# A change to a kernel

A Trainium2 kernel in raw Bass. Each change is traced through the code before it is run; then its result is given, and at the end why.

## The inputs

From the reference program:

~~~python
D_MODEL = 1024
BATCH = 1
SEQ = 512
DEPTH = 2
CHUNK = 64
N_A_LAYERS = DEPTH // 2
N_B_LAYERS = DEPTH - N_A_LAYERS
MIX_WIDTH = D_MODEL
MEM_TOKENS = 256
MEM_HEADS = 4
MEM_WIDTH = D_MODEL // 4
MEM_HEAD_DIM = MEM_WIDTH // MEM_HEADS
A_WIDTH = MIX_WIDTH - MEM_WIDTH
A_HEADS = 4
A_HEAD_DIM = A_WIDTH // A_HEADS
A_CONV = 4
B_HEAD_DIM = 64
B_HEADS = A_WIDTH // B_HEAD_DIM
B_WIDTH = B_HEADS * B_HEAD_DIM
BAND_CHUNKS = 9
BAND = BAND_CHUNKS * CHUNK
KV_PAD = BAND - CHUNK
MAX_REL = 128
REL_SIZE = MAX_REL + CHUNK
D_FF = ((8 * D_MODEL // 3 + 127) // 128) * 128
FFN_CONV = 3
A_IN = 4 * A_WIDTH + 2 * A_HEADS + MEM_WIDTH
B_IN = B_WIDTH + MEM_WIDTH
EPS = 1e-6
DEPTH_2 = 1
QBLOCK = 128
MIX_WIDTH_2 = D_MODEL
DIFF_HEADS = 4
DIFF_DH = 64
DIFF_VD = 2 * DIFF_DH
FOX_HEADS = 8
FOX_DH = 64
ROPE_THETA = 500000.0
ROPE_DIM = DIFF_DH // 4
D_FF_2 = ((8 * D_MODEL // 3 + 255) // 256) * 256
EPS_2 = 1e-5
NEG = -1e30
DIFF_QK_W = DIFF_HEADS * 2 * DIFF_DH
def setup_inputs(seed=0):
    out = dict(first_inputs(seed))
    for name, value in second_inputs(seed + 1).items():
        if name != "x":
            out[name + "_2"] = value
    return out
def setup_inputs(seed=0):
    import zlib
    import numpy as np
    out = dict(_drawn_inputs(seed))
    spreads = {}
    factors = {'a_conv_b': 5.89,
     'ffn_conv_b': 3.694,
     'norm1_g_2': 3.664,
     'lam_q1_2': 198.712,
     'lam_k1_2': 3.925,
     'lam_q2_2': 24.067,
     'subln_g_2': 14.808,
     'norm2_g_2': 4.481,
     'normf_g_2': 23.194,
     'lam_k2_2': 5.022}
    for name, (base, spread) in spreads.items():
        noise = np.random.default_rng([zlib.crc32(name.encode()), seed]).standard_normal(out[name].shape)
        drawn = base * np.exp(spread * noise) if base else spread * noise
        out[name] = __import__('jax').numpy.asarray(drawn.astype(out[name].dtype))
    for name, factor in factors.items():
        out[name] = (out[name] * factor).astype(out[name].dtype)
    return out
~~~

## The kernel

This version passes the check below. Parts that the changes do not touch are left out, as marked.

~~~python
from contextlib import ExitStack
from functools import partial
import numpy as np
import concourse.bass as bass
from concourse import mybir
F32 = mybir.dt.float32
F32R = mybir.dt.float32r
BF16 = mybir.dt.bfloat16
ALU = mybir.AluOpType
ACT = mybir.ActivationFunctionType
AX = mybir.AxisListType
NEG = -1e30
# ... lines 13 to 23 left out
def ffn_plan(up, upo, gate, gateo, down, idx):
    out = []
    for j0, j1, ks in ((0, 6, ((0, 4), (4, 4), (8, 4))), (6, 11, ((12, 4), (16, 3), (19, 3)))):
        for j in range(j0, j1):
            out.append((gate, idx, 0, 8, gateo + 256 * j, 256))
            out.append((up, idx, 0, 8, upo + 256 * j, 256))
        for mg in range(2):
            for k0, nk in ks:
                out.append((down, idx, k0, nk, 512 * mg, 512))
    return out
def plan():
# ... lines 35 to 37 left out
    u += [("a_w_out", 0, 0, 8, 256 * j, 256) for j in range(4)]
    u += ffn_plan("ffn_w_up", 0, "ffn_w_up", DFF, "ffn_w_down", 0)
    u += [("w_kv", None, 0, 8, 256 * j, 256) for j in range(6)]
    u += [("mem_w_kv", 1, 0, 8, 0, 256), ("mem_w_kv", 1, 0, 8, 256, 256)]
    u += [("b_w_in", 0, 0, 8, 256 * j, 256) for j in (3, 0, 1, 2)]
    u += [("b_w_out", 0, 0, 8, 256 * j, 256) for j in range(4)]
    u += ffn_plan("ffn_w_up", 0, "ffn_w_up", DFF, "ffn_w_down", 1)
    u += [("w_in_2", 0, 0, 8, 256 * j, 256) for j in (0, 1)]
    u += [("w_in_2", 0, 0, 8, 2952, 128)]
    u += [("w_in_2", 0, 0, 8, 256 * j, 256) for j in (2, 3, 4, 5, 6, 8, 10, 7, 9, 11)]
    u += [("w_out_2", 0, 0, 8, 256 * j, 256) for j in range(4)]
    u += ffn_plan("w_up_2", 0, "w_gate_2", 0, "w_down_2", 0)
    return u
UNITS = plan()
WOFF = [0]
for _u in UNITS:
    WOFF.append(WOFF[-1] + _u[3] * _u[5])
def columns():
    at, out = 0, {}
    for name, n in [("mix0", 8), ("mix1", 8), ("ffn0", 8), ("ffn1", 8), ("kv", 8), ("final", 8),
                    ("n1", 8), ("n2", 8), ("nf", 8), ("cw", 48), ("cb", 12), ("hg", 6),
# ... lines 59 to 66 left out
def score_order(lay):
    seq = [(x, v[0]) for v in lay for x in (0, 1)]
    at = {t: (L, bi, off) for t, L, bi, off in lay}
    out = []
    for x, t in seq:
        L, bi, off = at[t]
        out.append([x, t, L, (x, bi), off, (x, bi) not in [o[3] for o in out], False])
# ... lines 74 to 76 left out
def pairs_soft(stage):
    ps = []
    def some(kind, n, lay, sink, first):
        for m in range(n):
            ps.append({"kind": kind, "m": m, "lay": lay, "jlay": JF if lay is FULL256 else JL,
                       "sink": (sink, first + m), "p": len(ps), "order": score_order(lay),
# ... lines 83 to 100 left out
OUT_ORDER = {"A": ([6, 7, 0, 1, 2, 3, 5, 4], 5), "B": ([6, 7, 0, 1, 2, 3, 4, 5], 6),
# ... lines 102 to 104 left out
def order():
    steps, done = [], set()
    deferred, waiting, norms, timed = [], [], [], []
    now = {"conv": 0, "unit": 0, "tile": None}
    def put(*x):
        steps.append(x)
    def conv_ahead(end):
        while now["conv"] < min(end, len(UNITS)) and (now["conv"] < NCV or now["conv"] - NCV in done):
            for x in (0, 1):
                put("conv", now["conv"], x)
            now["conv"] += 1
    def take(ahead=2):
        n = now["unit"]
        now["unit"] += 1
        conv_ahead(n + ahead)
        return n
    def run_deferred():
        while deferred:
            put(*deferred.pop(0))
    def sink(*x):
        put(*x)
        if x[0] == "conv_in":
            deferred.append(("silu", x[1], x[2]))
        if x[0] == "gate":
            timed.extend([[1, ("gates_later",)], [2, ("gates_rest",)], [5, ("gate_columns",)], [6, ("m_rows",)]])
        if x[0] == "fg":
            timed.extend([[0, ("fg_later",)], [1, ("fg_rest",)], [3, ("rows",)]])
        if x[0] == "rope":
            deferred.append(("rope_later", x[1], x[2]))
    def tile_done(*x):
        waiting.append(x)
        run_deferred()
        for t in list(timed):
            t[0] -= 1
            if t[0] < 0:
                timed.remove(t)
                put(*t[1])
        if norms:
# ... lines 143 to 148 stand in the diff
    def flush_norms():
        while norms:
            step = norms.pop(0)
            if step:
                put(*step)
    def g_fm(nunits, acts, name, what, N=512, m0=0):
        m = m0
        for _ in range(nunits):
            n = take()
            for c in range(0, UNITS[n][5], 128):
                put("fm", name, m, n, c, acts, N, what)
                now["tile"] = ("lin", name, m)
                if c + 128 >= UNITS[n][5]:
                    done.add(n)
# ... lines 163 to 165 left out
    def g_tm(nunits, acts, name, what, ntt=4, u0=0):
        for un in range(u0, u0 + nunits):
            n = take()
            for t0 in range(0, ntt, 2):
                put("tm", name, t0, un, n, acts, what)
                now["tile"] = ("lin", name, t0, un)
                if t0 + 2 >= ntt:
                    done.add(n)
                tile_done(what, name, t0, un)
                yield
    def fm(*a, **k):
        for _ in g_fm(*a, **k):
            pass
    def tm(*a, **k):
        for _ in g_tm(*a, **k):
            pass
    def fill(gens, n):
        while gens and n > 0:
            try:
                next(gens[0])
                n -= 1
            except StopIteration:
                gens.pop(0)
    def rstd(i, eps):
        norms.extend([None, ("rstd_first", i, eps), ("rstd_second", i)])
    def mem_kv(name, between=None):
        fm(1, "mem" + name, "mk" + name, "mkcp", N=256)
        if between:
# ... lines 194 to 200 stand in the diff
            if before:
                before(p)
            early = p >= 2 and us[p - 2]["kind"] == "diff"
            if p < n:
                put("scores", stage, p)
            if early:
                put("values", stage, p - 2)
                put("od", stage, us[p - 2]["sink"][1], p - 2)
            if p < n:
                for x in (0, 1):
# ... lines 211 to 223 stand in the diff
                put("turn", stage, p - 1, 0)
            fill(gens, second)
            if between:
                between(p)
            if 1 <= p <= n:
                put("turn", stage, p - 1, 1)
            if p < n:
                for x in (0, 1):
                    put("norm_p", stage, p, x)
    opened = []
    def out_first(stage):
        for u in range(2):
            n = take(2 if u == 0 else 1)
            for c in (0, 128):
                put("out_first", stage, 2 * u + c // 128, n, c)
                opened.append((n, c))
                yield
    def out_rest(stage, nrm):
        m = 0
        while opened:
            n, c = opened.pop(0)
            put("out_rest", stage, m, n, c)
            if c:
                done.add(n)
                conv_ahead(n + 3)
            tile_done("res_norm", stage, m, nrm)
            m += 1
        for u in range(2, 4):
            n = take()
            for c in (0, 128):
                put("out_all", stage, m, n, c)
                if c:
                    done.add(n)
                tile_done("res_norm", stage, m, nrm)
                m += 1
    def ffn(i, acts, end):
        put("fence", f"ffn{i}")
        for half, (j0, j1, ks) in enumerate(HALVES):
# ... lines 262 to 267 left out
            for mg in range(2):
                k0 = 0
                for gi, nk in enumerate(ks):
                    n = take()
                    for mi in range(4):
                        put("down", i, half, mg, gi, mi, n, k0, nk)
                        if gi == 2:
                            put("res_ffn", i, half, 4 * mg + mi, hread if half else None)
                    done.add(n)
# ... lines 277 to 283 left out
    now["conv"] = 1
    take()
    put("mk_first", 0)
    done.add(0)
# ... lines 288 to 292 left out
    conv_ahead(4)
# ... lines 294 to 296 left out
    fm(1, "mix0", "gate", "gate")
    fm(1, "mix0", "qmA", "R")
    def qk(j):
        return [g_fm(1, "mix0", "q", "conv_in", m0=2 * j), g_fm(1, "mix0", "k", "conv_in", m0=2 * j)]
    put("lam")
    def vA(j):
        return [g_tm(1, "mix0", "vA", "v", u0=j)]
    gens = qk(0) + vA(0) + qk(1) + vA(1) + qk(2) + vA(2) + [g_fm(3, "mix0", "o", "o")]
    fill(gens, 1)
# ... lines 306 to 313 stand in the diff
            put("m_row", "E", 0)
    soft("A", gens, lambda p: ((1, 2), (2, 1), (1, 2), (1, 0))[p], rows_out)
    put("m_prep", 0)
# ... lines 317 to 320 left out
    put("m_scores", 0)
    put("m_prep", 2)
    fill(gens, 2)
# ... lines 324 to 330 stand in the diff
    put("m_norm", 0)
    put("m_norm", 1)
    for hd in (2, 3):
        put("m_row", "E", hd)
    fill(gens, 1)
    put("m_scores", 2)
# ... lines 337 to 348 stand in the diff
    fill(gens, 99)
    early = [out_first("A")]
    fill(early, 1)
    for t in (3, 5, 4):
        put("gated", t)
    fill(early, 3)
# ... lines 355 to 359 left out
    fm(3, "kv", "kB", "R")
# ... lines 361 to 363 left out
    rd = now["tile"]
    conv_ahead(now["unit"] + 2)
# ... lines 366 to 371 left out
    fm(1, "mix1", "qmB", "R")
    gens = [g_fm(3, "mix1", "qB", "R"), out_first("B")]
    put("fence", "band")
    for h in range(4):
        put("bias", h)
    def next_bias(p):
        if 2 <= p < 6:
            put("bias", 2 * p)
            put("bias", 2 * p + 1)
    soft("B", gens, lambda p: {6: (0, 0), 7: (0, 1), 8: (1, 1), 9: (1, 0)}.get(p, (1, 0)), None, next_bias)
    out_rest("B", "ffn1")
    rstd("ffn1", 60)
# ... lines 384 to 390 stand in the diff
    fm(2, "n1", "dq", "rope")
    fm(1, "n1", "fgate", "fg")
    fm(2, "n1", "dk", "rope")
    for j in range(2):
        for i, _ in enumerate(g_tm(1, "n1", "dv", "v", u0=j)):
            put("x_final", 4 * j + 2 * i)
            put("x_final", 4 * j + 2 * i + 1)
    run_deferred()
    gens = []
    for j in range(2):
        gens += [g_fm(1, "n1", "fq", "R", m0=2 * j), g_fm(1, "n1", "fk", "R", m0=2 * j),
                 g_tm(1, "n1", "fv", "v", u0=j)]
    put("fence", "fox")
# ... lines 404 to 412 stand in the diff
    def between_C(p):
        places.append(p)
        here = places.count(p) - 1
        for step in after_values.get((p, here), []):
            put(*step)
        if 3 <= p < 7 and here == 0:
# ... lines 419 to 425 stand in the diff
    put("sums_first")
    put("keep", 3)
    put("rstd_first", "last", 61)
# ... lines 429 to 431 left out
    return steps
# ... lines 433 to 436 left out
    def mark(self, engine, kind, *name):
        self.n[kind] = self.n.get(kind, 0) + 1
        self.value[(kind,) + name] = self.n[kind]
        self.latest[engine] = (kind, self.n[kind])
        return self.sems.get(kind), 1
    def at(self, kind, *name):
        if not self.sems:
            return None, 0
        return self.sems[kind], self.value[(kind,) + name]
# ... lines 446 to 455 left out
    def wait_ge(self, sem, value):
        if sem is not None and self.passed.get(sem.name, 0) < value:
            self.passed[sem.name] = value
            self.e.wait_ge(sem, value)
class Dry:
    def _(self, *a, **k):
# ... lines 462 to 464 left out
    affine_select = dma_start = then_inc = wait_ge = _
def program(nc, wall, xt, memt, colsd, biasd, consts, rope, out):
    ctx = ExitStack()
    with ctx:
# ... lines 469 to 471 left out
        at = ev.at
# ... lines 473 to 493 left out
        sq = [place(f"sq{i}", [128, 512]) for i in range(2)]
# ... lines 495 to 524 left out
        acc2 = gg = None
        for i in range(3):
            top[0] = base
            if i == 1:
                acc2 = place("acc2", [128, 512])
# ... lines 530 to 550 left out
        bias = [place(f"bias{i}", [128, 512]) for i in range(4)]
        space["B"] = soft_space("B", 1280)
        top[0] = base_C
        dq, dmL = both("dq", [128, 4, 512], "dqr")
# ... lines 555 to 583 left out
        s_bias = [sem(f"bias{i}") for i in range(4)]
        s_first = [sem(f"first{i}") for i in range(3)] + [s_raw[0]]
# ... lines 586 to 645 left out
        def soft_drain(stage, u, key):
# ... lines 647 to 660 left out
        od_diag = [diag, acc]
        def tensor(e):
            w, mark = Lane(e), partial(ev.mark, "pe")
            turns, drained = list(range(8)), [None] * 8
            def bank(name, drain, hold=False):
                b = turns.pop(0)
                if not hold:
                    turns.append(b)
# ... lines 669 to 682 left out
            def sums(b, src, col0, key):
# ... lines 684 to 686 left out
                mm.then_inc(*mark(*key))
            def spread(what, b, before, key, d=diag):
                w.wait_ge(*at("diag", what, 3))
# ... lines 690 to 697 stand in the diff
                    for m in mixed_at(stage, k):
                        w.wait_ge(*at(*m))
                    H, L = mixed(stage, k)
                    for i, (ww, x) in enumerate(((W[0], H), (W[0], L), (W[1], H))):
                        mm = e.matmul(ps[b][:, :], ww[:, k, c:c + 128], x, start=(k == seq[0] and i == 0),
                                      stop=(k == seq[-1] and i == 2))
                mm.then_inc(*mark(*key))
            for what, *a in STEPS:
                if what == "start":
                    b, _ = bank("start", None)
# ... lines 708 to 730 left out
                elif what == "keep":
                    b, _ = bank("keep", None)
# ... lines 733 to 779 left out
                elif what == "rstd_first":
                    if a[0] == "last":
                        b = BANK[("rs", "last")]
                        w.wait_ge(*at("sqA", "last", 7))
                        for i in range(4):
                            mm = e.matmul(ps[b][:, i:i + 1], sq[1][:, i * 128:i * 128 + 128], ones[:, 0:1],
# ... lines 786 to 804 left out
                elif what == "join_first":
# ... lines 806 to 808 left out
                    w.wait_ge(*at("accP", "n1", 7))
                    sums(b, acc, 0, ("sums", "n1"))
                    w.wait_ge(*at("acc2", 7))
                    sums(b, acc2, 4, ("sums", "join"))
# ... lines 813 to 818 stand in the diff
                    b, before = bank("gf", ("gateD", "z"))
                    if before:
                        w.wait_ge(*at(*before))
# ... lines 822 to 832 left out
                elif what == "scores":
# ... lines 834 to 837 left out
                    for x, t, L, key, c, opens, last in u["order"]:
                        if opens:
                            bs[key] = bank(("s", stage, p) + key, soft_drain(stage, u, key))
                    for m in soft_qk_at(u):
                        w.wait_ge(*at(*m))
                    for x, t, L, key, c, opens, last in u["order"]:
                        b, before = bs[key]
# ... lines 845 to 849 left out
                        if last and not masked:
                            mm.then_inc(*mark("scores", stage, p, *key))
                    if masked:
                        for x, t, L, key, c, opens, last in u["order"]:
                            mm = e.matmul(ps[bs[key][0]][:, c + L - 128:c + L], identb, mcaus, start=False, stop=last)
                            if last:
                                mm.then_inc(*mark("scores", stage, p, *key))
                elif what == "turn":
                    stage, p, x = a
                    u = SOFT[stage][p]
                    P, _ = soft_P(u, x)
# ... lines 861 to 893 left out
                elif what == "m_scores":
# ... lines 895 to 899 left out
                    for n in (0, 1):
                        for hd, (j, L, bi, off) in ([(hd, v) for hd in (h0, h0 + 1) for v in JL] if n == 0 else
# ... lines 902 to 905 left out
                            t, r, _ = pieces(hd)[n]
# ... lines 907 to 913 left out
                elif what == "m_values":
                    hd = a[0]
                    P = Pm[hd % 3]
# ... lines 917 to 929 left out
                elif what == "m_sums":
# ... lines 931 to 939 left out
                elif what in ("out_first", "out_rest", "out_all"):
                    stage, m, n, c = a
                    seq, early = OUT_ORDER[stage]
# ... lines 943 to 946 left out
                    if what == "out_first":
                        out_part(stage, b, n, c, seq[:early], ("outa", stage, m))
                    elif what == "out_rest":
                        b = BANK[("out", stage, m)]
# ... lines 951 to 957 stand in the diff
                    i, half, mg, gi, mi, n, k0, nk = a
                    m = 4 * mg + mi
                    W = [x[n % NCV][:, 0:nk * 512].rearrange("p (k c) -> p k c", k=nk) for x in (WH, WL)]
                    if gi == 0:
                        if mi == 0:
                            held = [bank(("down", i, half, 4 * mg + x), ("xf", i, half, 4 * mg + x))
# ... lines 964 to 966 left out
                    b = BANK[("down", i, half, m)]
                    for kx in range(nk):
                        k = k0 + kx
                        w.wait_ge(*at(*weights_at(n, kx)))
                        w.wait_ge(*at("fH", i, half, k))
                        w.wait_ge(*at("fL", i, half, k))
# ... lines 973 to 976 left out
                    mm.then_inc(*mark("down", i, half, mg, gi, mi))
                    FREED[n] = ("down", i, half, mg, gi, mi)
# ... lines 979 to 1012 left out
        def scalar(e):
            w, mark = Lane(e), partial(ev.mark, "act")
            for what, *a in STEPS:
# ... lines 1016 to 1043 left out
                elif what == "mem_part":
                    mr, mH, _, landed = mem_layer[a[0]]
# ... lines 1046 to 1057 left out
                elif what == "square":
# ... lines 1059 to 1061 left out
                    elif mul == "act":
                        if k >= 4:
                            w.wait_ge(*at("accD", "mix0", k - 2))
                        e.activation(sq[k % 2][:, :], X[:, k, :], ACT.Square).then_inc(*mark("sqA", "mix0", k))
# ... lines 1066 to 1091 left out
                elif what == "gates_later":
# ... lines 1093 to 1095 left out
                    e.activation(gt, gt, ACT.Ln, bias=1.0).then_inc(*mark("gateA", "ln"))
# ... lines 1097 to 1135 left out
                elif what == "silu":
                    name, m = a
                    dst, _ = conv_dst[name]
# ... lines 1139 to 1205 left out
                elif what == "m_values":
                    hd = a[0]
                    for n, (t, r, _) in enumerate(pieces(hd)):
# ... lines 1209 to 1220 stand in the diff
                elif what == "gated":
                    t = a[0]
                    w.wait_ge(*at("mgate", t))
                    e.activation(mixH_A[:, t, :], q[:, t, :], ACT.Copy).then_inc(*mark("mxH", t))
                elif what == "res_norm":
# ... lines 1226 to 1231 left out
                    else:
                        for x in SQ_USED.get((st, m), [("accP", st, m - 2)] if m > 2 else []):
                            w.wait_ge(*at(*x))
                        e.activation(sq[m % 2][:, :], X[:, m, :], ACT.Square).then_inc(*mark("sqA", st, m))
                elif what == "g":
# ... lines 1237 to 1244 left out
                    else:
                        e.activation(y[:, :], gq[:, :], ACT.Identity, bias=col(f"fb{i}", m),
# ... lines 1247 to 1249 left out
                elif what == "u":
                    name, m = a
                    i = int(name[1])
                    half = m >= 12
# ... lines 1254 to 1259 left out
                elif what == "res_ffn":
                    i, half, m, hread = a
# ... lines 1262 to 1269 left out
                    if i == 1:
                        w.wait_ge(*at("gg"))
                        w.wait_ge(*at(*hread))
                        e.activation(hH[:, m, :], X[:, m, :], ACT.Copy, scale=gg[:, m:m + 1]).then_inc(
                            *mark("hH", "n1", m))
                        if m == 0:
                            e.activation(acc2[:, :], X[:, 0, :], ACT.Square, scale=col("final")).then_inc(
                                *mark("sqB", 0))
                        else:
                            if m >= 2:
                                w.wait_ge(*at("accP", st, m - 1))
                            e.activation(sq[(m + 1) % 2][:, :], X[:, m, :], ACT.Square,
                                         scale=col("final", m)).then_inc(*mark("sqB", m))
# ... lines 1283 to 1285 left out
                    else:
                        if i == 1 and m >= 2:
                            w.wait_ge(*at("acc2", m - 1))
                        elif m > 2:
                            w.wait_ge(*at("accD" if i == 2 else "accP", st, m - 2))
                        e.activation(sq[m % 2][:, :], X[:, m, :], ACT.Square).then_inc(*mark("sqA", st, m))
# ... lines 1292 to 1294 left out
                elif what == "join_first":
                    w.wait_ge(*at("sums", "join"))
                    e.activation(small[:, 0:4], ps[BANK[("rs", "join")]][:, 0:4], ACT.Sqrt, bias=small[:, 60:61],
                                 scale=1.0 / 1024).then_inc(*mark("rsq", "n1"))
                    w.wait_ge(*at("jsq", 1))
                    e.activation(small[:, 44:48], small[:, 40:44], ACT.Sqrt, bias=small[:, 61:62]).then_inc(
                        *mark("rsq", "join"))
                elif what == "join_second":
                    w.wait_ge(*at("spread", "n1"))
# ... lines 1304 to 1309 stand in the diff
                    h = a[0]
                    if h >= 4:
                        w.wait_ge(*at("sxb", "B", h // 2, h % 2, 1))
                    e.dma_start(bias[h % 4][:, :], biasd[:, h * 512:h * 512 + 512]).then_inc(s_bias[h % 4], 16)
                elif what == "rope_load":
                    e.dma_start(RC[:, :], rope[:, 0:512]).then_inc(s_RC, 16)
                    e.dma_start(RS[:, :], rope[:, 512:1024]).then_inc(s_RS, 16)
                elif what == "fg_later":
# ... lines 1318 to 1321 left out
                    e.activation(t, t, ACT.Ln, bias=1.0).then_inc(*mark("fgA", "ln"))
# ... lines 1323 to 1334 left out
                elif what == "od":
                    _, hd, i = a
                    w.wait_ge(*at("pv", "C", i))
                    e.activation(dq[:, hd, :], ps[BANK[("v", "C", i)]][:, :], ACT.Copy, scale=2.0 ** -40).then_inc(
# ... lines 1339 to 1342 left out
                elif what == "od_spread":
                    hd = a[0]
                    w.wait_ge(*at("odD", hd, "y"))
                    e.activation(dmH[:, hd, :], dq[:, hd, :], ACT.Copy).then_inc(*mark("odH", hd))
        def vector(e):
            w, mark = Lane(e), partial(ev.mark, "dve")
            def diagonal(what, c, key, n=4, d=diag):
                w.wait_ge(*at(*key))
# ... lines 1351 to 1359 left out
                                              op1=ALU.mult)
            def low_part(st, k, g):
                w.wait_ge(*at("hH", st, k))
# ... lines 1363 to 1368 stand in the diff
                elif what == "fence":
                    ev.join("dve", a[0])
                    for eng in ("pe", "act", "pool"):
# ... lines 1372 to 1380 left out
                elif what == "mem_part":
                    mr, mH, mL, _ = mem_layer[a[0]]
# ... lines 1383 to 1388 left out
                elif what == "scaled":
                    st, k, _ = a
# ... lines 1391 to 1395 left out
                elif what == "square":
                    st, k, adder, mul = a
                    if k >= 1:
                        w.wait_ge(*at("sqA" if mul == "act" else "sqP", "mix0", k))
                        w.wait_ge(*(at("accD", "mix0", k - 1) if k > 1 else at("sqA", "mix0", 0)))
                        e.tensor_tensor(acc[:, :], acc[:, :], sq[k % 2][:, :], ALU.add).then_inc(
# ... lines 1402 to 1409 left out
                elif what == "join_first":
                    p = ps[BANK[("rs", "join")]]
                    w.wait_ge(*at("rsq", "n1"))
# ... lines 1413 to 1422 left out
                    for x in RCOL_USED["n1"]:
                        w.wait_ge(*at(*x))
                    e.tensor_tensor(small[:, 4:8], small[:, 36:40], small[:, 32:36], ALU.mult).then_inc(
# ... lines 1426 to 1431 stand in the diff
                    w.wait_ge(*at("lin", name, m))
                    w.wait_ge(*at("Rsb", "mix0"))
                    times_R(O[0:8, 0, :], ps[BANK[(name, m)]][0:8, :], rows=slice(0, 8)).then_inc(
                        *mark("gate", name, m))
                elif what == "gates_later":
                    w.wait_ge(*at("gates", "f"))
                    e.tensor_scalar(gz, ps[BANK["gf"]][0:4, :], col("gf", p=slice(0, 4)), None, ALU.add).then_inc(
# ... lines 1439 to 1442 left out
                elif what == "gates_rest":
# ... lines 1444 to 1446 left out
                    e.tensor_tensor(gt, gt, gz, ALU.add).then_inc(*mark("gateD", "sp"))
                    e.memset(ga, 1.0).then_inc(*mark("gateD", "one"))
                    w.wait_ge(*at("gateD", "one"))
                    e.tensor_tensor_scan(gz, ga, gt, 0.0, ALU.mult, ALU.add).then_inc(*mark("gateD", "cum"))
                    w.wait_ge(*at("gateD", "cum"))
                    e.tensor_scalar(gt, O[0:4, 0, :], col("gi", p=slice(0, 4)), None, ALU.add).then_inc(
                        *mark("gateD", "i"))
                    w.wait_ge(*at("gateD", "i"))
                    e.tensor_tensor(gt, gt, gz, ALU.add).then_inc(*mark("gateD", "a"))
# ... lines 1456 to 1476 left out
                elif what == "conv_in":
# ... lines 1478 to 1485 left out
                    for d in (1, 2, 3):
                        if d > 1:
                            w.wait_ge(*at("cvD", name, m, d - 1))
                        e.scalar_tensor_tensor(out=dst[:, m, d:512], in0=s[:, 0:512 - d],
                                               scalar=col("cw", 12 * (3 - d) + c0 + m), in1=dst[:, m, d:512],
                                               op0=ALU.mult, op1=ALU.add).then_inc(*mark("cvD", name, m, d))
# ... lines 1492 to 1518 left out
                elif what == "norm_p":
# ... lines 1520 to 1522 left out
                    second = u["kind"] == "diff" and x == 1
# ... lines 1524 to 1533 left out
                    for t, L, bi, off in u["lay"]:
                        o = bi * 512 + off
                        if second:
                            e.scalar_tensor_tensor(out=P[:, o:o + L], in0=P[:, o:o + L], scalar=st[:, 12 + t:13 + t],
                                                   in1=soft_P(u, 0)[0][:, o:o + L], op0=ALU.mult,
                                                   op1=ALU.add).then_inc(*mark("nrD", stage, p, x, t))
# ... lines 1540 to 1568 left out
                elif what == "m_scores":
                    for hd in (a[0], a[0] + 1):
                        P = Pm[hd % 3]
# ... lines 1572 to 1578 left out
                elif what == "m_values":
                    hd = a[0]
                    t, r, _ = pieces(hd)[1]
# ... lines 1582 to 1616 left out
                elif what == "res_norm":
                    stage, m, st = a
                    w.wait_ge(*at("out", stage, m))
                    e.tensor_tensor(X[:, m, :], X[:, m, :], ps[BANK[("out", stage, m)]][:, :], ALU.add).then_inc(
                        *mark("xo", stage, m))
                    low_part(st, m, col(st, m))
                elif what == "g":
# ... lines 1624 to 1631 left out
                    if i < 2:
                        w.wait_ge(*at("fcvA", i, m))
                        for d, c in ((1, 22 + m), (2, m)):
                            if d == 2:
                                w.wait_ge(*at("fcvD", i, m, 1))
                            e.scalar_tensor_tensor(out=y[:, d:512], in0=gq[:, 0:512 - d], scalar=col(f"fw{i}", c),
                                                   in1=y[:, d:512], op0=ALU.mult, op1=ALU.add).then_inc(
# ... lines 1639 to 1647 left out
                                    ALU.mult).then_inc(*mark("fz", name, m))
                elif what == "res_ffn":
                    i, half, m, _ = a
                    st = FFN_NEXT[i]
# ... lines 1652 to 1664 stand in the diff
                        e.tensor_tensor(acc[:, :], acc[:, :], sq[m % 2][:, :], ALU.add).then_inc(
                            *mark("accD", st, m))
                elif what == "gg":
                    e.tensor_tensor(gg[:, :], col("final", 0, 8), col("n1", 0, 8), ALU.mult).then_inc(*mark("gg"))
# ... lines 1669 to 1673 left out
                elif what == "lam_later":
# ... lines 1675 to 1678 left out
                    e.tensor_scalar(small[:, 12:13], small[:, 12:13], -0.2, None, ALU.add).then_inc(
                        *mark("lamD", "neg"))
                elif what == "fg":
                    name, m = a
                    w.wait_ge(*at("lin", name, m))
                    w.wait_ge(*at("Rsb", "n1"))
                    times_R(Gf[96:128, :], ps[BANK[(name, m)]][96:128, :], rows=slice(96, 128)).then_inc(
                        *mark("fgG", name, m))
                elif what == "fg_later":
                    z, t = g3[0][:, :], g3[1][:, :]
                    w.wait_ge(*at("fgates"))
                    e.tensor_scalar(z, ps[BANK["fgf"]][0:8, :], col("bf", p=slice(0, 8)), None, ALU.add).then_inc(
# ... lines 1691 to 1694 left out
                elif what == "fg_rest":
# ... lines 1696 to 1699 left out
                    e.tensor_tensor(t, t, z, ALU.add).then_inc(*mark("fgD", "sp"))
                    e.memset(one, 1.0).then_inc(*mark("fgD", "one"))
                    w.wait_ge(*at("fgD", "one"))
                    e.tensor_tensor_scan(ncum[:, :], one, t, 0.0, ALU.mult, ALU.add).then_inc(*mark("fgD", "n"))
                elif what == "rope":
                    name, m = a
                    w.wait_ge(*at("lin", name, m))
                    w.wait_ge(*at("Rsb", "n1"))
                    for x in ROPE_BEFORE[(name, m)]:
                        w.wait_ge(*at(*x))
                    times_R(U1[m % 2][:, :], ps[BANK[(name, m)]][:, :], 0.125 if name == "dq" else 1.0).then_inc(
                        *mark("ropeU", name, m))
                elif what == "rope_later":
# ... lines 1713 to 1718 left out
                    e.tensor_tensor(U2[m % 2][:, :], ps[BANK[("rope", name, m)]][:, :], RS[:, :], ALU.mult).then_inc(
# ... lines 1720 to 1722 left out
                    e.tensor_tensor(dst[:, m, :], dst[:, m, :], U2[m % 2][:, :], ALU.add).then_inc(
                        *mark("rope", name, m))
                elif what == "x_final":
                    k = a[0]
                    w.wait_ge(*at("Rsb", "join"))
                    w.wait_ge(*at("hL", "n1", k))
                    w.wait_ge(*at("sqB", k))
                    w.wait_ge(*at("sqA", "n1", k))
# ... lines 1731 to 1737 left out
                elif what == "od_two":
                    hd = a[0]
                    w.wait_ge(*at("odsum", hd))
                    e.tensor_scalar(small[:, 16 + 4 * hd:20 + 4 * hd], ps[BANK[("odn", hd)]][:, 0:4], 1.0 / 128,
                                    1e-5 * 2.0 ** -80, ALU.mult, ALU.add).then_inc(*mark("odD", hd, "m"))
# ... lines 1743 to 1759 left out
                elif what == "store":
                    for h, k, n in STORES:
# ... lines 1762 to 1764 left out
                        R = ps[BANK[("R", "last", h)]][:, 0:256].rearrange("p (o t) -> p o t", o=1)
                        e.tensor_tensor(o, o, R.broadcast_to([128, n, 256]), ALU.mult).then_inc(*mark("yD", h, k))
        def gpsimd(e):
            w, mark = Lane(e), partial(ev.mark, "pool")
            for what, *a in STEPS:
# ... lines 1770 to 1782 left out
                elif what == "mem_part":
                    mr, mH, mL, _ = mem_layer[a[0]]
# ... lines 1785 to 1790 left out
                elif what == "square":
                    st, k, adder, mul = a
                    if mul == "pool":
# ... lines 1794 to 1796 left out
                        e.tensor_tensor(sq[k % 2][:, :], X[:, k, :], X[:, k, :], ALU.mult).then_inc(
# ... lines 1798 to 1802 left out
                elif what == "m_scores":
                    for hd in (a[0], a[0] + 1):
                        P = Pm[hd % 3]
# ... lines 1806 to 1811 left out
                elif what == "m_values":
                    hd = a[0]
                    t, r, _ = pieces(hd)[0]
# ... lines 1815 to 1824 left out
                elif what == "res_norm":
                    stage, m, st = a
                    if m:
                        w.wait_ge(*at("sqA", st, m))
                        w.wait_ge(*(at("accP", st, m - 1) if m > 1 else at("sqA", st, 0)))
                        e.tensor_tensor(acc[:, :], acc[:, :], sq[m % 2][:, :], ALU.add).then_inc(
# ... lines 1831 to 1838 left out
                elif what == "u":
                    name, m = a
                    i = int(name[1])
                    half = m >= 12
                    k = m - 12 * half
                    w.wait_ge(*at("fH", i, int(half), k))
                    e.tensor_tensor(F[i]["L"][:, k, :], F[i]["Z"][m % 2][:, :], F[i]["H"][:, k, :].bitcast(F32),
                                    ALU.subtract).then_inc(*mark("fL", i, int(half), k))
                elif what == "res_ffn":
                    i, half, m, _ = a
                    st = FFN_NEXT[i]
                    if half and i < 2 and m:
                        w.wait_ge(*at("sqA", st, m))
                        w.wait_ge(*(at("accP", st, m - 1) if m > 1 else at("sqA", st, 0)))
                        e.tensor_tensor(acc[:, :], acc[:, :], sq[m % 2][:, :], ALU.add).then_inc(
                            *mark("accP", st, m))
                elif what == "bias":
                    h = a[0]
                    w.wait_ge(s_bias[h % 4] if ev.sems else None, 16 * (h // 4 + 1))
                    e.memset(bias[h % 4][0:64, 448:512], NEG).then_inc(*mark("biasN", h))
# ... lines 1859 to 1865 left out
                elif what == "od_low":
# ... lines 1867 to 1870 left out
                    e.tensor_tensor(sq[hd % 2][:, :], dq[:, hd, :], dq[:, hd, :], ALU.mult).then_inc(
                        *mark("odsq", hd))
                elif what == "od_spread":
                    hd = a[0]
                    w.wait_ge(*at("odH", hd))
                    e.tensor_tensor(dmL[:, hd, :], dq[:, hd, :], dmH[:, hd, :].bitcast(F32), ALU.subtract).then_inc(
# ... lines 1877 to 1930 left out
        for i, (x, _) in enumerate(DIAG_SEQ):
# ... lines 1932 to 1948 left out
        def _(e):
            sync(e)
        @block.scalar
        def _(e):
            scalar(e)
        @block.vector
        def _(e):
            vector(e)
        @block.gpsimd
        def _(e):
            gpsimd(e)
        @block.tensor
        def _(e):
# ... lines 1962 to 1977 left out
    C, S = np.ones((128, 512), np.float32), np.zeros((128, 512), np.float32)
# ... lines 1979 to 1982 left out
def kernel(**inputs):
# ... lines 1984 to 2010 left out
    bias = np.ascontiguousarray(z["b_rel_bias"][0][:, idx].transpose(1, 0, 2).reshape(128, 12 * 512))
    consts, rope = shape_constants()
# ... lines 2013 to 2019 left out
    args = [nc.dram_tensor("in_" + n, a.shape, F32, kind="ExternalInput").ap() for n, a in arrays.items()]
    args.append(nc.dram_tensor("out_y", (128, 4096), F32, kind="ExternalOutput").ap())
# ... lines 2022 to 2025 left out
~~~

## The check

Each version is built for the chip and then run in the instruction-level simulator with its race detector on. The run must end, and the outputs must be finite and agree with the reference within bounds. A version can fail by a data race, a semaphore race, a deadlock, NaN or inf, wrong values, a read of memory that it has not written, or a refusal by the build. The simulator fills memory that was never written with NaN and refuses most reads of bytes that still belong to an earlier tile.

## Change 1, to the kernel above

~~~diff
--- before.py
+++ after.py
@@ -143,6 +143,8 @@
             step = norms.pop(0)
             if step:
                 put(*step)
+                if step[0] == "join_second":
+                    deferred.append(("join_third",))
         if not norms:
             while waiting:
                 sink(*waiting.pop(0))
@@ -194,7 +196,7 @@
             conv_ahead(now["unit"] + 2)
             between()
         tm(1, "mem" + name, "mv" + name, "mvcp", ntt=2)
-    def soft(stage, gens, per, before=None, after=None, between=None):
+    def soft(stage, gens, per, before=None, between=None):
         us = SOFT[stage]
         n = len(us)
         for p in range(n + 2):
@@ -211,13 +213,14 @@
                     put("probs", stage, p, x)
             if early:
                 put("od_low", us[p - 2]["sink"][1])
-            if after:
-                after(p)
+            first, second = per(p)
+            if p >= n:
+                fill(gens, first)
             if p >= 2 and not early:
                 put("values", stage, p - 2)
                 put(us[p - 2]["sink"][0], stage, us[p - 2]["sink"][1], p - 2)
-            first, second = per(p)
-            fill(gens, first)
+            if p < n:
+                fill(gens, first)
             if between:
                 between(p)
             if 1 <= p <= n and 0 in us[p - 1]["turned"]:
@@ -306,8 +309,7 @@
     put("lam_later")
     fill(gens, 1)
     def rows_out(p):
-        if p:
-            conv_ahead(now["unit"] + 2)
+        conv_ahead(now["unit"] + 2)
         if p == 3:
             for hd in (0, 1):
                 put("m_row", "M", hd)
@@ -324,7 +326,10 @@
     put("m_values", 0)
     put("m_values", 1)
     put("m_prep", 3)
-    fill(gens, 2)
+    fill(gens, 1)
+    put("m_den", 0)
+    put("m_den", 1)
+    fill(gens, 1)
     put("m_sums", 0)
     put("m_sums", 1)
     fill(gens, 1)
@@ -337,12 +342,14 @@
     fill(gens, 2)
     put("m_values", 2)
     put("m_values", 3)
-    fill(gens, 2)
+    fill(gens, 1)
+    put("m_den", 2)
+    put("m_den", 3)
+    fill(gens, 1)
     put("m_sums", 2)
     put("m_sums", 3)
     for t in range(3):
         put("gated", t)
-    fill(gens, 1)
     put("m_norm", 2)
     put("m_norm", 3)
     run_deferred()
@@ -384,7 +391,7 @@
     put("fence", "acc2")
     put("gg")
     ffn(1, "ffn1", None)
-    norms.extend([("join_first",), ("join_second",)])
+    norms.extend([None, ("join_first",), ("join_second",)])
     put("fence", "C")
     put("rope_load")
     put("chunk_bias")
@@ -404,9 +411,9 @@
     gens.append(out_first("C"))
     after_values = {(2, 1): [("od_two", 0)], (3, 1): [("od_two", 1)], (4, 1): [("od_two", 2)],
                     (5, 1): [("od_two", 3)], (6, 0): [("od_all",)], (6, 1): [("od_diag", 0), ("od_diag", 1)],
-                    (7, 0): [("od_spread", 0), ("od_spread", 1), ("od_diag", 2), ("od_diag", 3)]}
+                    (7, 1): [("od_spread", 0), ("od_spread", 1), ("od_diag", 2), ("od_diag", 3)]}
     places = []
-    def after_C(p):
+    def last_spreads(p):
         if p == 8:
             put("od_spread", 2)
             put("od_spread", 3)
@@ -419,7 +426,7 @@
             put("cum", 2 * (p - 3))
             put("cum", 2 * (p - 3) + 1)
     soft("C", gens, lambda p: {4: (1, 0), 5: (1, 0), 6: (1, 0), 7: (1, 0), 8: (1, 1), 9: (1, 1)}.get(p, (1, 1)),
-         None, after_C, between_C)
+         last_spreads, between_C)
     out_rest("C", "n2")
     rstd("n2", 61)
     ffn(2, "n2", None)
@@ -690,8 +697,8 @@
                 if before:
                     w.wait_ge(*at(*before))
                 e.matmul(ps[b][:, :], ones, d[:, :], start=True, stop=True).then_inc(*mark(*key))
-            def out_part(stage, b, n, c, ks, key):
-                seq, _ = OUT_ORDER[stage]
+            def out_part(stage, b, n, c, ks, key, alone=False):
+                seq = ks if alone else OUT_ORDER[stage][0]
                 W = [x[n % NCV][:, :].rearrange("p (k c) -> p k c", k=8) for x in (WH, WL)]
                 for k in ks:
                     w.wait_ge(*at(*weights_at(n, k)))
@@ -813,6 +820,7 @@
                 elif what == "join_second":
                     b, before = bank(("R", "n1"), ("Rsb", "n1"))
                     spread("n1", b, before, ("spread", "n1"))
+                elif what == "join_third":
                     b, before = bank(("R", "join"), ("Rsb", "join"))
                     spread("join", b, before, ("spread", "join"))
                 elif what == "gates_later":
@@ -951,7 +959,7 @@
                         out_part(stage, b, n, c, seq[early:], ("out", stage, m))
                         turns.append(b)
                     else:
-                        out_part(stage, b, n, c, seq, ("out", stage, m))
+                        out_part(stage, b, n, c, list(range(8)), ("out", stage, m), True)
                     if what != "out_first":
                         FREED[n] = ("out", stage, m)
                 elif what == "down":
@@ -1209,12 +1217,14 @@
                         w.wait_ge(*at("mvalues", hd, n))
                         e.activation(q[r, t, :], ps[BANK[("mv", hd, n)]][r, :], ACT.Copy).then_inc(
                             *mark("mnum", hd, n))
-                elif what == "m_sums":
+                elif what == "m_den":
                     hd = a[0]
                     r = slice(64, 128) if hd % 2 == 0 else slice(0, 64)
                     w.wait_ge(*at("mden", hd, 1))
                     e.activation(den[hd % 2][r, :], den[hd % 2][r, :], ACT.Square, scale=3e-6 ** 0.5).then_inc(
                         *mark("mden2", hd))
+                elif what == "m_sums":
+                    hd = a[0]
                     w.wait_ge(*at("mfac", hd, 0))
                     e.activation(fac[hd % 2][:, :], fac[hd % 2][:, :], ACT.Sqrt, scale=1.0 / 192).then_inc(
                         *mark("mfacA", hd))
@@ -1304,6 +1314,7 @@
                     for x in R_USED["n1"]:
                         w.wait_ge(*at(*x))
                     e.activation(Rsb[:, :], ps[BANK[("R", "n1")]][:, :], ACT.Copy).then_inc(*mark("Rsb", "n1"))
+                elif what == "join_third":
                     w.wait_ge(*at("spread", "join"))
                     e.activation(acc2[:, :], ps[BANK[("R", "join")]][:, :], ACT.Copy).then_inc(*mark("Rsb", "join"))
                 elif what == "bias":
@@ -1363,6 +1374,10 @@
                 e.scalar_tensor_tensor(out=hL[:, k, :], in0=X[:, k, :], scalar=g,
                                        in1=hH[:, k, :].bitcast(F32), op0=ALU.mult,
                                        op1=ALU.subtract).then_inc(*mark("hL", st, k))
+            def add_square(m):
+                w.wait_ge(*at("sqB", m))
+                w.wait_ge(*(at("acc2", m - 1) if m > 1 else at("sqB", 0)))
+                e.tensor_tensor(acc2[:, :], acc2[:, :], sq[(m + 1) % 2][:, :], ALU.add).then_inc(*mark("acc2", m))
             for what, *a in STEPS:
                 if what == "start":
                     pass
@@ -1426,6 +1441,7 @@
                         *mark("rcol", "n1"))
                 elif what == "join_second":
                     diagonal("n1", small[:, 4:8], ("rcol", "n1"))
+                elif what == "join_third":
                     diagonal("join", small[:, 32:36], ("rcol", "n1"))
                 elif what == "gate":
                     name, m = a
@@ -1652,13 +1668,12 @@
                     w.wait_ge(*at("down", i, half, m // 4, 2, m % 4))
                     e.tensor_tensor(X[:, m, :], X[:, m, :], ps[BANK[("down", i, half, m)]][:, :], ALU.add).then_inc(
                         *mark("xf", i, half, m))
+                    if half and i == 1 and m > 1:
+                        add_square(m - 1)
                     if half and i < 2:
                         low_part(st, m, col("kv", m) if i == 0 else gg[:, m:m + 1])
-                    if half and i == 1 and m:
-                        w.wait_ge(*at("sqB", m))
-                        w.wait_ge(*(at("acc2", m - 1) if m > 1 else at("sqB", 0)))
-                        e.tensor_tensor(acc2[:, :], acc2[:, :], sq[(m + 1) % 2][:, :], ALU.add).then_inc(
-                            *mark("acc2", m))
+                    if half and i == 1 and m == 7:
+                        add_square(7)
                     if half and i == 2 and 0 < m < 7:
                         w.wait_ge(*at("sqA", st, m))
                         w.wait_ge(*(at("accD", st, m - 1) if m > 1 else at("sqA", st, 0)))
~~~

### Trace

1. The hunks, in order:
 - `flush_norms` queues `join_third` in `deferred` after `join_second`.
 - `soft` loses its parameter `after`. Its fill for p >= n moves ahead of the values.
 - `rows_out` calls `conv_ahead` at p = 0 too.
 - `m_den` steps are added, and two fills are split or dropped.
 - `norms` gets a leading None before `join_first`.
 - `after_values` moves (7, 0) to (7, 1). `after_C` becomes `last_spreads`, passed as `before`.
 - `out_part` gains `alone`; `out_all` uses k = 0..7.
 - The PE, ACT and DVE bodies of `join_third` are cut out of `join_second` (bank R/join, `acc2`, `diag`).
 - ACT `m_den` takes the Square of `den`.
 - `add_square(m)` on DVE is delayed by one m (`acc2`, `sq`).

2. `add_square`. For i == 1, half 1:
 - m = 0 makes none, and neither does m = 1.
 - m = 2 makes add 1: it waits `sqB` 1 and `sqB` 0, and reads sq[0].
 - m = 5 makes add 4, on sq[1].
 - m = 7 makes add 6, then add 7 after `low_part`. All of 1..7 are marked once, in order.
 
 Can ACT overwrite a square early? At m, ACT writes sq[(m+1)%2] after `accP` m-1, which read that buffer. It writes sq[m%2] after `acc2` m-1, whose add read sq[m%2]. Both reads are covered. Is there a cycle? ACT at m = 2 waits for `acc2` 1 after marking hH 2 and sqB 2. DVE makes add 1 after xf 2, needing only sqB 1, so it does not wait for ACT's later work. None is seen here.

3. `out_part` with `alone`. `seq = ks`, so start falls at k = 0, i = 0 and stop at k = 7, i = 2, with eight distinct k. For `out_first` and `out_rest`, `alone` is False and seq is still the whole stage order, so the group opens once and closes once. The mixed operands are waited for each k by `for m in mixed_at(stage, k)`. Bank and accumulation stay sound.

4. `join_third`. PE takes its bank and runs `spread("join", ...)`; DVE runs `diagonal("join", small[:, 32:36], ...)`; ACT waits `at("spread", "join")` and copies into `acc2`. All three read the same STEPS, and each wait went with its body. `x_final` waits `at("Rsb", "join")`. The step is put by `run_deferred` at the next `tile_done`, and the explicit `run_deferred()` follows the x_final steps. Could x_final come first in STEPS? The dq, fgate and dk tiles precede it, each calling `run_deferred`, and norms flushes over the first few of those. So join_third comes before x_final. The hazard on small[:, 32:36] and on `diag` rests partly on lines left out.

5. `m_den`. ACT waits `at("mden", hd, 1)` and squares `den[hd % 2]` in the same rows as before. The writer of mden is left out. The step follows `m_values` by one fill, and m_sums 0 and 1 come after it. The mfac part keeps its own wait. Nothing printed makes mden depend on a later ACT step.

6. `rows_out` at p = 0: `conv_ahead` is bounded by `now["conv"] - NCV in done`, so no unit is converted before its slot's last reader has been put. The dropped fill is recovered by `fill(gens, 99)`. The stage A `per` tuple is indexed once for each p, as before.

7. Callers of `soft`. The old signature was `soft(stage, gens, per, before=None, after=None, between=None)`; the new one is `(stage, gens, per, before=None, between=None)`.
 - Stage A passes `rows_out` fourth, so it is `before` in both.
 - Stage C was changed to `last_spreads, between_C`, which fits. At p = 8 od_spread 2 and 3 come after od_diag 2 and 3, put at (7, 1). That fits too.
 - Stage B is not in the diff: `soft("B", gens, lambda p: ..., None, next_bias)`. Its fifth argument was `after`, and is now `between`.

8. How often is `between` called? There is one `if between: between(p)` ahead of the turn of x = 0, and another after `fill(gens, second)`. The code of C confirms two: `here = places.count(p) - 1` with keys (p, 0) and (p, 1). `after(p)` was called once. `next_bias` has no count of visits, only `if 2 <= p < 6`, so it puts its steps twice:
 - p = 2: bias 4, 5, then bias 4, 5 again.
 - p = 4: 8, 9, 8, 9.
 - p = 5: 10, 11, 10, 11.

9. Run slot 0. Bias 0 brings `s_bias[0]` to 16. At p = 2 ACT handles `bias` 4: it waits `at("sxb", "B", 2, 0, 1)`, then issues the DMA into `bias[0]` with +16. The second visit meets the same sxb wait, already passed, so `Lane` emits nothing, and a second DMA into `bias[0]` is issued with another +16. No wait on `s_bias[0]` or on `biasN` stands before it. The Trainium skill's DMA page says two DMAs on one engine or queue are not ordered in their writes; only the completion semaphore orders them. So the two writes of `bias[0]` have no order.

10. The Pool side. `bias` 4 waits `16 * (4 // 4 + 1)` = 32 and then runs `e.memset(bias[h % 4][0:64, 448:512], NEG)`. The repeated Pool step again asks for 32, not 48, and memsets again. So the second DMA, which covers all 128 × 512, is ordered with neither memset. Its data can replace the NEG block. Unit 4's bias add would wait for biasN, which does not include count 48 either, so its read of `bias[0]` also meets the DMA unordered.

11. The semaphore side. With both DMAs in flight, the wait for 32 can be filled by increments from either, the case the skill's DMA page warns of. Later bias 8 waits for 48, which the duplicate of bias 4 alone supplies, so its memset may also come before its own load. That is a second description of the same fault. Even if the two DMAs were treated as finishing in queue order, the second DMA against the memset would remain an unordered pair.

12. Does the doubling hang or refuse? `mark` merely counts biasN twice and keeps the later value; Pool's waits are all reachable. No deadlock follows.

13. Weighing. The join split, the delayed squares and the single-group output close on printed waits. The positional argument of stage B does not: each of biases 4..11 is loaded twice, with nothing between the second DMA and the memset or the first DMA. The race exists on every schedule and comes at p = 2 of stage B. A semaphore race is the nearest alternative label, and wrong values would come only later. The forecast is a data race on `bias[0]`.

Verdict before the run: it fails with a data race (chance of passing: 4 in 100).

### Result

The version failed with a data race.

~~~text
RaceCondition: Single-core race (core 0)
WRITE(bias0_145) without proper synchronization with prior op WRITE(bias0_145) that updates bias0 to 32, but this WRITE only waited on bias0 >= 16. Both are SDMA packets (numbered per (queue, engine) ring, over the whole run, in the order their producers registered them): prior is packets on HWDGE queue of Activation (qActDynamicHW) engines 0,1,2,3,4,5,6,7,8,9,10,11,12,13,14,15 (#22 on engine 0); current is packets on HWDGE queue of Activation (qActDynamicHW) engines 0,1,2,3,4,5,6,7,8,9,10,11,12,13,14,15 (#24 on engine 0): same ring (engine 0), but no packet from #22 up to (not including) #24  [cut]
Prior Instruction I-1315 : ACT DMACopy wait:S[s_sxb]>=20 out=[dt.float32@bias0_145_set:[[512, 128], [1, 512]]] in=[dt.float32@in_bias_set+2048:[[6144, 128], [1, 512]]] queue=qActDynamicHW mode=Copy oob_is_err=True cce_op=AluOpType.bypass single_packet=False ant_dge_precooked=True  update:S[bias0]+=16
Current Instruction I-1320 : ACT DMACopy out=[dt.float32@bias0_145_set:[[512, 128], [1, 512]]] in=[dt.float32@in_bias_set+2048:[[6144, 128], [1, 512]]] queue=qActDynamicHW mode=Copy oob_is_err=True cce_op=AluOpType.bypass single_packet=False ant_dge_precooked=True  update:S[bias0]+=16
~~~

## Trying a fix

Step 9 found it. Prior I-1315 and current I-1320 both load offset 2048, which is 4 * 512, `bias` 4; the prior raises bias0 to 32, while the current waited only for 16. The message is cut after #24. Each p must queue its loads once.

~~~diff
--- before.py
+++ after.py
@@ -382,6 +382,8 @@
     for h in range(4):
         put("bias", h)
+    asked = []
     def next_bias(p):
-        if 2 <= p < 6:
+        if 2 <= p < 6 and p not in asked:
+            asked.append(p)
             put("bias", 2 * p)
             put("bias", 2 * p + 1)
~~~

Each of biases 4 to 11 is now loaded once, at the first visit, after the probs of its p. The counts 32 and 48 again match one load per use of a slot. The loads come after the values, later than before the change, but two units ahead of their use. The main risk is a hidden fault in stage C: the added None lets rope 0, 1 and 2 precede their `rope_later` steps, with `U1[m % 2]` shared. Chance of passing: 80 in 100.

The patched version deadlocked.

~~~text
DeadlockException: Deadlock detected!
simulate(): machine quiescent with 12 timeline(s) still parked — deadlock:
  Core 0: PE waits for DVE, DVE waits for PE.
  Core 0: PE is stuck at I-12230 (EventSemaphore, just before kernel.py:701): s_diag (Sem193) is 20 and must be >= 24. DVE I-4290 (TensorScalarPtr, kernel.py:1367) would add 1, but comes 2 instructions after I-4287, where DVE is stuck; 25 more instructions would add to it.
  Core 0: DVE is stuck at I-4287 (EventSemaphore, just before kernel.py:1372): s_roped (Sem149) is 0 and must be >= 1. PE I-12234 (Matmult, kernel.py:1010) would add 1, but comes 3 instructions after I-12230, where PE is stuck; 7 more instructions would add to it.
  Core 0: PL is stuck at I-5558 (TensorTensor, kernel.py:1881): s_ropeU (Sem221) is 2 and must be >= 3. DVE I-4288 (TensorScalarPtr, kernel.py:1372) would add 1, but comes 1 instruction after 
~~~

### A second try, on top of the first

The race on bias0 is gone; a second fault of the change, hidden by it, shows. PE needs s_diag 24 and has 20: likely the four columns of `diagonal("join", ...)`, whose first is DVE I-4290. DVE is stuck before I-4288, the third increment of s_ropeU, so at rope dq 2; it needs s_roped 1, likely the matmul of `rope_later` dq 0. The added None puts `join_second` at the third dq tile, where `waiting` holds dq 0, 1 and 2. All three ropes are put at once, ahead of the deferred `join_third` and `rope_later` 0. PE meets `join_third` first, and DVE meets rope 2 first: a cycle. A repair must put both deferred steps before rope 2. Without None the flush holds only two ropes, and `join_third` stays split and deferred. The message is cut in its Pool line.

~~~diff
--- before.py
+++ after.py
@@ -394,5 +394,5 @@
     put("gg")
     ffn(1, "ffn1", None)
-    norms.extend([None, ("join_first",), ("join_second",)])
+    norms.extend([("join_first",), ("join_second",)])
     put("fence", "C")
     put("rope_load")
~~~

`join_first` follows dq tile 0 and `join_second` tile 1, where ropes 0 and 1 are put. At tile 2, `run_deferred` puts `join_third`, `rope_later` 0 and 1, and only then comes rope 2. DVE writes the join diagonal before it waits on s_roped, so the cycle is gone. This is the placement before the change, apart from the split. Left-out tables of last readers and the later `od_spread` moves are the remaining risk, which weighs modestly. Chance of passing: 84 in 100.

The patched version passed the check.

The pass confirms both patches together, in the simulator; the patched version was not run on a chip. They cure both faults and keep the join split, but give up the None, one tile of delay. "A repair must put both deferred steps before rope 2" is too strong: `rope_later` 0 alone ahead of it would break this cycle, untried. The readings of s_diag and s_roped, marked likely, rest on left-out lines.

## Why change 1 failed

The rule comes from the message and the skill's DMA page: the same ring does not order two writes of the same bytes, and a wait on the first one's full completion count does. In the passing kernel above, `after(p)` ran once per trip, so each load had one turn.

The second fault has its own rule: two engines that walk one list of steps deadlock when each waits for a step that the other meets later. Before the change the join diagonal was written in `join_second`, ahead of every rope, and only two ropes were flushed at once.

A chip could be harmed too by the double loads, though this was not run. The reported pair carries equal bytes, but the extra 16 lets bias 8's wait for 48 pass before its own load. The second load can also overwrite the `NEG` block that Pool wrote.

The trace in hindsight. The forecast was right, and for the right cause. Steps 7 to 9 decided it: the unchanged stage B call, the two `between` calls, and the second DMA without a wait.

Step 1 is false in "`flush_norms` queues `join_third`": the hunk's `if not norms:` / `while waiting:` tail belongs to `tile_done`, and `flush_norms` is printed separately, unchanged. Its count "two fills are split or dropped" is also short: two `fill(gens, 2)` calls are split and one `fill(gens, 1)` is dropped, which makes three. Neither slip bears on the forecast.

Step 13 is false in "The join split, the delayed squares and the single-group output close on printed waits": with the added None, the join split deadlocked once the race was gone. Step 4 placed `join_third` against `x_final`, but not against the three ropes that the flush puts ahead of it.

The memset overlap of step 10 and the 48 count of step 11 were not reported. The patched version has neither, since each head loads once.

Steps 4 and 5 rested partly on left-out lines. The patched version keeps the join split and `m_den`, so its pass settles those doubts for the simulator, without the None.

To carry over. When a parameter is removed from a function with positional callbacks, check every call that the diff leaves alone, and count how often the newly bound hook runs. A second DMA into the same bytes of one slot must be ordered after the first one's completion, for instance by a wait on its full count or on a step that comes behind a wait for that count. The wait that stood before the first DMA, repeated or dropped as a duplicate, gives no such order. When a step is deferred, recount what the queue releases ahead of it, and compare the order in which each engine meets those steps.
